# A change to a kernel

A Trainium2 kernel in raw Bass. Each change is traced through the code before it is run; then its result is given, and at the end why.

## The inputs

From the reference program:

~~~python
D_MODEL = 1024
BATCH = 1
SEQ = 1024
DEPTH = 2
N_MIXERS = 2
EXPAND = 2
D_INNER = EXPAND * D_MODEL
HEAD_SIZE = 64
N_HEADS = D_INNER // HEAD_SIZE
LORA_DECAY = 64
LORA_A = 64
LORA_V = 32
N_LERP = 6
CONV_WIDTH = 3
N_RWKV = (DEPTH + 1) // 2
N_CONV = DEPTH // 2
RMS_EPS = 1e-6
GN_EPS = 64e-5
L2_EPS = 1e-12
DEPTH_2 = 1
D_MIX = D_MODEL
ATT_HEADS = 8
ATT_HEAD_DIM = 64
ATT_WIDTH = ATT_HEADS * ATT_HEAD_DIM
KV_LATENT = 128
IDX_HEADS = 8
IDX_DIM = 32
TOPK_MAX = 256
Q_BLOCK = 128
SSM_WIDTH = D_MIX - ATT_WIDTH
GROUP_CH = 16
N_GROUPS = SSM_WIDTH // GROUP_CH
STATE = 64
DT_MIN = 0.001
DT_MAX = 0.1
LN_EPS = 1e-5
DEEPNORM_ALPHA = (2 * DEPTH_2) ** 0.25
DEEPNORM_BETA = (8 * DEPTH_2) ** -0.25
SPLITS = (ATT_WIDTH, KV_LATENT, IDX_HEADS * IDX_DIM, IDX_DIM, IDX_HEADS, ATT_WIDTH, SSM_WIDTH, SSM_WIDTH)
D_IN = sum(SPLITS)
_drawn_inputs = setup_inputs
def setup_inputs(seed=0):
    out = dict(first_inputs(seed))
    for name, value in second_inputs(seed + 1).items():
        if name != "x":
            out[name + "_2"] = value
    return out
def setup_inputs(seed=0):
    import zlib
    import numpy as np
    out = dict(_drawn_inputs(seed))
    spreads = {}
    factors = {'a_w1': 4.399,
     'a_w2': 4.371,
     'a_lnw': 4.951,
     'a_lnb': 4.961,
     'b_norm': 2.926,
     'final_norm': 2.872,
     'kv_norm_g_2': 8.0,
     'w_uk_2': 3.329,
     'w_uv_2': 2.762,
     'log_dt_2': 64.0,
     'a_re_2': 64.0,
     'a_im_2': 64.0,
     'b_re_2': 64.0,
     'b_im_2': 64.0,
     'c_re_2': 64.0,
     'c_im_2': 64.0,
     'b_glu_2': 64.0,
     'ln_b_2': 5.699}
    for name, (base, spread) in spreads.items():
        noise = np.random.default_rng([zlib.crc32(name.encode()), seed]).standard_normal(out[name].shape)
        drawn = base * np.exp(spread * noise) if base else spread * noise
        out[name] = __import__('jax').numpy.asarray(drawn.astype(out[name].dtype))
    for name, factor in factors.items():
        out[name] = (out[name] * factor).astype(out[name].dtype)
    return out
~~~

## The kernel

This version passes the check below. Parts that the changes do not touch are left out, as marked.

~~~python
import math
from contextlib import ExitStack
import concourse.bass as bass
from concourse import mybir
F32 = mybir.dt.float32
F32R = mybir.dt.float32r
ACT = mybir.ActivationFunctionType
ALU = mybir.AluOpType
P = 128
SEQ = 1024
D = 1024
DI = 2048
ND = D // P
NF = DI // P
HEAD = 64
HALF = 512
NHALF = SEQ // HALF
CH = 64
NCH = 4
PASS = NCH * CH
NPASS = HALF // PASS
CONV = 3
LORA = 64
RMS_EPS = 1e-6
GN_EPS = 64e-5
# ... lines 26 to 35 left out
        self.nc.all_engine_barrier()
def build_constants(nc, sb, block, s, scratch, base):
    k = dict(base)
# ... lines 39 to 45 stand in the diff
    def _(pool):
        count = [0]
        def step(ins):
            count[0] += 1
            ins.then_inc(s["const_step"], 1)
            pool.wait_ge(s["const_step"], count[0])
        def select(t, compare, base, pattern, mult, fill, blocks=None):
            v = t[:, :] if blocks is None else t[:, :].rearrange("p (a b) -> p a b", b=blocks)
            step(nc.gpsimd.affine_select(out=v, in_=v, compare_op=compare, fill=fill, base=base,
                                         pattern=pattern, channel_multiplier=mult))
        step(nc.gpsimd.memset(k["ident"][:, :], 0.0))
# ... lines 57 to 63 left out
        def by_head(name, src):
            for hd in range(2):
                r = slice(hd * HEAD, (hd + 1) * HEAD)
                step(nc.gpsimd.tensor_copy(k[name][r, :], src[r, r]))
# ... lines 68 to 70 left out
        step(nc.gpsimd.tensor_tensor(work[:, :], k["ident"][:, :], work[:, :], ALU.add))
# ... lines 72 to 76 left out
        step(nc.gpsimd.tensor_scalar(work[:, :], k["b16"][:, :], -1.0, 0.0, ALU.mult, ALU.add))
        select(work, ALU.is_ge, -1, [[1, P]], -1, 0.0)
        by_head("neg16u", work)
        step(nc.gpsimd.tensor_scalar(work[:, :], k["b16"][:, :], -1.0, 0.0, ALU.mult, ALU.add))
        select(work, ALU.is_ge, -1, [[-1, P]], 1, 0.0)
        by_head("neg16l", work)
        step(nc.gpsimd.tensor_tensor(work[:, :], k["b16"][:, :], k["b32"][:, :], ALU.subtract))
        select(work, ALU.is_ge, -1, [[-1, P]], 1, 0.0)
        by_head("neg32l", work)
        step(nc.gpsimd.tensor_tensor(work[:, :], k["b32"][:, :], k["b64"][:, :], ALU.subtract))
# ... lines 87 to 93 stand in the diff
def rwkv_block(nc, d, x1t, base):
    with ExitStack() as ctx:
        def sb(name, shape, dt=F32):
            return ctx.enter_context(nc.sbuf_tensor("a_" + name, shape, dt))
        s = Semaphores(nc, "a_")
        bank = [ctx.enter_context(nc.psum_tensor(f"a_bank{i}", [P, HALF], F32)) for i in range(8)]
# ... lines 100 to 109 left out
        yT = sb("yT", [P, NF, HALF])
        wt = sb("wt", [P, 4, ND, P])
        wo = [wt[:, 2 * i:2 * i + 2, :, :].rearrange("p a b c -> p (a b) c") for i in range(2)]
# ... lines 113 to 119 stand in the diff
            pair[i]["AR"] = sb(f"p{i}_AR", [P, NCH, 2, CH])
            pair[i]["pc"] = sb(f"p{i}_pc", [P, NVEC])
        trs = sb("trs", [P, 4, NCH, CH])
        tr = {n: trs[:, i, :, :] for i, n in enumerate("ABVK")}
        xtok = sb("xtok", [P, PASS // P, D])
        sc = {n: sb("sc_" + n, [P, NCH, CH]) for n in ("Arb", "Aak", "Ark", "M32", "M64")}
        iv1, iv2, pr12 = (sb(n, [P, 2, NCH, CH]) for n in ("iv_1", "iv_2", "pr_12"))
        iv = {"S1": iv1[:, 0, :, :], "E1": iv1[:, 1, :, :], "S2": iv2[:, 0, :, :], "E2": iv2[:, 1, :, :], "X": sb("iv_X", [P, NCH, CH])}
# ... lines 128 to 134 stand in the diff
        lwa1 = sb("lwa1", [P, ND, 2 * LORA])
        lwa1m = sb("lwa1m", [P, ND, 2 * LORA])
        ends = sb("ends", [P, 4, HALF])
        rows1 = ends[:, 0, 0:P]
        rows2 = ends[:, 0, P:2 * P]
        osb = [ends[:, i, :] for i in range(2)]
        resid = [ends[:, 2 + i, :] for i in range(2)]
        sqt = [t["y"], t["ysq"]]
        xx = [t["yn"], t["sg"]]
# ... lines 144 to 147 left out
        with nc.Block() as block:
            k = build_constants(nc, sb, block, s, [ends[:, 1, i * P:(i + 1) * P] for i in range(4)], base)
            @block.sync
            def _(sp):
                for i, n in enumerate(VEC):
                    src = d[n][0] if n != "a_rk" else d[n][0].rearrange("h n -> (h n)")
                    sp.dma_start(rows1[i * NF:(i + 1) * NF, :], src.rearrange("(r c) -> r c", c=P)).then_inc(s["rows"], 16)
                sp.dma_start(rows2[0:ND, :], d["a_norm"][0].rearrange("(r c) -> r c", c=P)).then_inc(s["rows"], 16)
                sp.dma_start(rows2[ND:7 * ND, :], d["a_mu"][0].rearrange("j (r c) -> (j r) c", c=P)).then_inc(s["rows"], 16)
# ... lines 157 to 159 left out
            def _(pe):
                pe.wait_ge(s["rows"], 16 * (len(VEC) + 2))
                pe.wait_ge(s["const"], 1)
                nv, nd = len(VEC) * NF, 7 * ND
                nc.tensor.transpose(bank[0][:, 0:nv], rows1[0:nv, :], k["ident"][0:nv, 0:nv]).then_inc(s["pg"], 1)
# ... lines 165 to 171 stand in the diff
                nc.vector.memset(S_all[:, :, :], 0.0)
                nc.vector.memset(lwa2[:, :, :], 0.0).then_inc(s["lwa2_zero"], 1)
                nc.vector.memset(S4[:, 0, :], 0.0).then_inc(s["prk"], 1)
                nc.vector.memset(S4[:, 1, :], 0.0).then_inc(s["pv"], 1)
                nc.vector.memset(S4[:, 2, :], 0.0).then_inc(s["bv"], 1)
                nc.vector.memset(S4[:, 3, :], 0.0).then_inc(s["xT"], 1)
                nc.vector.memset(S4[:, 4, :], 0.0).then_inc(s["bdR"], 1)
# ... lines 179 to 190 left out
            def _(act):
                act.wait_ge(s["const"], 1)
                nc.scalar.activation(t["y"][:, 0:1], k["ident"][:, 0:1], ACT.Copy).then_inc(s["bonus_out"], 1)
                nc.scalar.activation(t["ysq"][:, 0:1], k["ident"][:, 0:1], ACT.Copy).then_inc(s["resid"], 2)
        HEADS = [slice(i * HEAD, (i + 1) * HEAD) for i in range(2)]
# ... lines 196 to 208 left out
        with nc.Block() as block:
# ... lines 210 to 239 left out
            def _(pe):
                mm, ident = nc.tensor.matmul, k["ident"]
                def before(ps, h):
                    pe.wait_ge(s["xtok"], 16 * ps + 16)
                    pe.wait_ge(s["dve_pass"], ps + 1)
                    pe.wait_ge(s["osb"], h * ND + 2)
# ... lines 246 to 249 left out
                    for c in range(ND):
                        pe.wait_ge(s["sq"], ps * ND + c + 1)
                        mm(bank[0][:, 0:PASS], k["ones"][:, :], sqt[c % 2][:, :], start=(c == 0), stop=(c == ND - 1)).then_inc(s["sq_used"], 1)
                    m = ps * NF
                    pe.wait_ge(s["wk"], (m + 1) * 48)
                    for c in range(ND):
                        pe.wait_ge(s["xx"], ps * ND + c + 1)
                        h_c, first, last = hT[:, c, 1:PASS + 1], c == 0, c == ND - 1
                        mm(bank[3][:, 0:PASS], lwa1[:, c, :], h_c, start=first, stop=False)
                        mm(bank[3][:, 0:PASS], lwa1m[:, c, :], xx[c % 2][:, :], start=False, stop=last).then_inc(s["lwa_used"], 1)
# ... lines 260 to 263 left out
                def at_tiles():
                    pe.wait_ge(s["const"], 1)
                def columns_of(o, src, col):
                    for c in range(NCH):
                        for rows in HEADS:
                            r = mm(o[rows, c:c + 1], src[rows, c * CH:(c + 1) * CH], col[rows, 0:1], start=True, stop=True)
                    return r
                def rows_of(o, col):
                    for c in range(NCH):
                        for rows in HEADS:
                            r = mm(o[rows, c * CH:(c + 1) * CH], col[rows, c:c + 1].to_broadcast([HEAD, CH]), ident[rows, rows], start=True, stop=True)
                    return r
                def by_head(o, lhs, src):
                    for rows in HEADS:
                        r = mm(o[rows, :], lhs[rows, 0:HEAD], src[rows, :], start=True, stop=True)
                    return r
                def low_rank(m):
# ... lines 281 to 283 left out
                    mm(bank[0][:, PASS:], lwa2[:, 1, :], hwa[:, :], start=True, stop=True).then_inc(s["pwa"], 1)
# ... lines 285 to 299 left out
                def gate(m, lo, hi):
                    if lo == 0:
                        pe.wait_ge(s["wg"], (m + 1) * 16)
                        pe.wait_ge(s["gs"], m + 1)
# ... lines 304 to 306 left out
                def vals(m, lo, hi, bk=1):
                    if lo == 0:
                        pe.wait_ge(s["wv"], (m + 1) * 16)
                        if bk == 1:
                            pe.wait_ge(s["k2"], m + 1)
# ... lines 312 to 314 left out
                def key_norm(m):
                    there = pe.compute_val(m + 1)
                    at_tiles()
                    pe.wait_ge(s["ksq"], there)
                    columns_of(bank[6], t["ksq"], base["ones"]).then_inc(s["pss"], 1)
                def key_norm_out(m):
                    there = pe.compute_val(m + 1)
                    at_tiles()
                    pe.wait_ge(s["rn"], there)
                    rows_of(bank[6], col4["rinv"]).then_inc(s["prinv"], 1)
                def bonus_sum(m, e):
                    there = pe.compute_val(m + 1)
# ... lines 327 to 347 stand in the diff
                    gate(m, 0, ND)
                    receptance(m, 0, ND)
# ... lines 350 to 352 left out
                def step(n, par, p, q, m, p_before=None):
                    bdt, e2 = pair[par], pair[1 - par]
                    ready = pe.compute_val(n + 1)
                    def quad(bk, lhs, rhs, wide=CH, at=0):
                        for c in range(NCH):
# ... lines 358 to 367 stand in the diff
                            what(m, lo, hi)
                    A, R = bdt["AR"][:, :, 0, :], bdt["AR"][:, :, 1, :]
                    V = bdt["v"][:, :].rearrange("p (c n) -> p c n", n=CH)
                    AR = bdt["AR"][:, :, :, :].rearrange("p c w t -> p c (w t)")
                    two = pe.compute_val(n + 2)
                    at_tiles()
                    pe.wait_ge(s["bd"], two)
                    quad(3, bdt["B"], AR, 2 * CH).then_inc(s["N"], 1)
                    quad(4, A, bdt["B"]).then_inc(s["Mm"], 1)
                    two = pe.compute_val(n + 2)
                    at_tiles()
                    pe.wait_ge(s["bonus_out"], two)
                    quad(5, bdt["K"], AR, 2 * CH).then_inc(s["Aak"], 1)
                    chained = pe.compute_val(n * NCH + 1)
                    at_tiles()
                    pe.wait_ge(s["Sc"], chained)
# ... lines 384 to 391 stand in the diff
                    fill(keys, 0, 2)
                    at_tiles()
                    pe.wait_ge(s["S1E1"], ready)
# ... lines 395 to 402 stand in the diff
                    pe.wait_ge(s["Arb_out"], ready)
                    quad(3, iv["E2"], iv["X"]).then_inc(s["pX2"], 1)
                    at_tiles()
                    pe.wait_ge(s["trAB_out"], ready)
# ... lines 407 to 413 stand in the diff
                    pe.wait_ge(s["S4E4"], ready)
                    quad(2, iv["S1"], iv["E1"]).then_inc(s["pE8"], 1)
                    at_tiles()
# ... lines 417 to 419 left out
                    at_tiles()
# ... lines 421 to 425 left out
                    at_tiles()
                    pe.wait_ge(s["X8"], ready)
# ... lines 428 to 434 stand in the diff
                    merged = pe.compute_val(2 * n + 1)
                    at_tiles()
# ... lines 437 to 439 left out
                    at_tiles()
                    pe.wait_ge(s["X32"], ready)
                    quad(4, sc["M64"], iv["X"])
                    turn(4, iv["X"], PASS).then_inc(s["pZY"], 1)
                    at_tiles()
                    pe.wait_ge(s["trVK_out"], ready)
                    quad(7, sc["Aak"], tr["V"]).then_inc(s["pW0"], 1)
# ... lines 447 to 461 left out
                    quad(4, iv["X"], pr["W0"], at=PASS).then_inc(s["pP12"], 1)
                    fill(vals, 2, 5)
                    def heads(bk, at, c, lhs, rhs, start, stop):
                        for rows in HEADS:
                            r = mm(bank[bk][rows, at + c * CH:at + (c + 1) * CH], lhs[rows, c, :], rhs[rows, c, :], start=start, stop=stop)
                        return r
                    at_tiles()
                    pe.wait_ge(s["P12"], ready)
                    quad(3, pr["P1"], tr["B"]).then_inc(s["pG"], 1)
                    if m is not None:
                        unit = pe.compute_val(m + 2)
                        at_tiles()
                        pe.wait_ge(s["bd"], unit)
# ... lines 475 to 482 left out
                    quad(5, pr["P1"], sc["Arb"]).then_inc(s["pR"], 1)
                    fill(vals, 5, ND)
                    if m is not None:
                        gated = pe.compute_val(m + 2)
                        at_tiles()
                        pe.wait_ge(s["gs"], gated)
                    at_tiles()
                    pe.wait_ge(s["G"], ready)
                    for c in range(NCH):
                        if c:
                            states = pe.compute_val(n * NCH + c + 1)
# ... lines 494 to 510 stand in the diff
                            n = h * ND + j * 2 + i
                            pe.wait_ge(s["dve_pass"], (h + 1) * NPASS + 1)
                            pe.wait_ge(s[f"wo{i}"], 16 * (h * (ND // 2) + j) + 16)
                            pe.wait_ge(s["osb"], n + 1)
                            for c in range(NF):
                                mm(bank[i][:, :], wo[i][:, c, :], yT[:, c, :], start=(c == 0), stop=False)
                            pe.wait_ge(s["resid"], n + 3)
                            for b in range(HALF // P):
                                r = mm(bank[i][:, b * P:(b + 1) * P], resid[i][:, b * P:(b + 1) * P], ident[:, :], start=False, stop=(b == HALF // P - 1))
# ... lines 520 to 522 left out
            def _(act):
                a = nc.scalar.activation
                def before(ps, h):
                    act.wait_ge(s["dve_pass"], ps + 1)
                    for i in range(2):
                        act.wait_ge(s[f"x1t{i}"], 16 * (h * (ND // 2)) + 16)
                    for c in range(ND):
# ... lines 530 to 533 left out
                        a(sqt[c % 2][:, :], bank[c][:, 0:PASS], ACT.Square).then_inc(s["sq"], 1)
                    act.wait_ge(s["msq"], ps + 1)
                    a(t["var"][:, :], t["var"][:, :], ACT.Sqrt).then_inc(s["rms"], 1)
# ... lines 537 to 539 left out
                def rates(m, e):
                    act.wait_ge(s["pwa"], m + 1)
                    act.wait_ge(s["pc"], m + 1)
                    act.wait_ge(s["bd"], m + 1)
                    a(t["sg"][:, :], bank[0][:, 0:PASS], ACT.Tanh, bias=e["pc"][:, HW0:HW0 + 1], scale=0.5).then_inc(s["tw"], 1)
                    a(t["as"][:, :], bank[0][:, PASS:], ACT.Tanh, bias=e["pc"][:, HA0:HA0 + 1], scale=0.5).then_inc(s["ta"], 1)
                def decays(m, e):
# ... lines 547 to 549 left out
                    a(t["eN"][:, :], t["Ls"][:, :], ACT.Exp, scale=DECAY).then_inc(s["eLN"], 1)
                def keys(m, e):
                    act.wait_ge(s["pk"], m + 1)
                    a(t["ksq"][:, :], bank[1][:, 0:PASS], ACT.Square, scale=e["pc"][:, KK:KK + 1]).then_inc(s["ksq"], 1)
                    a(t["kk"][:, :], bank[1][:, 0:PASS], ACT.Copy, scale=e["pc"][:, KK:KK + 1]).then_inc(s["kr"], 1)
                def vals(m, e, bk=1):
                    act.wait_ge(s["pv"], m + 2)
                    act.wait_ge(s["bv"], m + 1)
                    a(e["v"][:, :], bank[bk][:, 0:PASS], ACT.Copy).then_inc(s["vcp"], 1)
                def bonus(m, e):
                    act.wait_ge(s["pbon"], m + 1)
                    a(e["bon"][:, :], bank[5][:, 0:PASS], ACT.Copy).then_inc(s["bonus_out"], 1)
                def gate(m, e):
                    act.wait_ge(s["pg"], m + 2)
                    act.wait_ge(s["tail"], m + 1)
                    a(e["gs"][:, :], bank[2][:, 0:PASS], ACT.Tanh, scale=0.5).then_inc(s["tg"], 1)
                def first(m, par, p, ps):
# ... lines 567 to 573 left out
                def step(n, par, p, q, m, p_before=None):
                    e = pair[1 - par]
                    def copy(tile, bk, done, scale=1.0):
# ... lines 577 to 592 stand in the diff
                    copy_two(iv2, 2, "S2E2")
                    act.wait_ge(s["pE4"], ready)
                    act.wait_ge(s["X1"], ready)
                    copy_two(iv1, 7, "S4E4")
                    if m is not None:
# ... lines 598 to 600 left out
                    if m is not None:
# ... lines 602 to 609 left out
                    copy(pr["W0"], 7, "W0c")
                    if m is not None:
                        bonus(m, e)
                        gate(m, e)
                    act.wait_ge(s["pP12"], ready)
                    copy_two(pr12, 4, "P12", scale=-1.0)
# ... lines 616 to 624 stand in the diff
                            n = h * ND + j * 2 + i
                            act.wait_ge(s["dve_pass"], (h + 1) * NPASS + 1)
                            act.wait_ge(s["xres"], 16 * h + 16)
                            act.wait_ge(s["pout"], n + 1)
                            a(resid[i].rearrange("p (b n) -> p b n", n=P), xres[:, :, bass.ds((j * 2 + i) * P, P)], ACT.Copy).then_inc(s["resid"], 1)
                        for i in range(2):
                            n = h * ND + j * 2 + i
                            act.wait_ge(s["osb"], n + 3)
                            nc.scalar.dma_start(x1t[bass.ds((j * 2 + i) * P, P), bass.ds(h * HALF, HALF)], osb[i]).then_inc(s[f"x1t{i}"], 16)
                loops(act, before, first, step, after)
# ... lines 635 to 637 left out
            def _(pool):
# ... lines 639 to 643 left out
                def before(ps, h):
                    for c in range(ND):
# ... lines 646 to 650 left out
                        if c:
                            pool.wait_ge(s["xx"], n)
                        else:
# ... lines 654 to 660 stand in the diff
                        root(n - 1)
                    if m is not None:
                        bonus(m, pair[1 - par])
                    else:
                        root(n)
                loops(pool, before, lambda m, par, p, ps: bonus(m, pair[par]), step, lambda h: None)
            @block.vector
            def _(v):
                tt, ts, stt = nc.vector.tensor_tensor, nc.vector.tensor_scalar, nc.vector.scalar_tensor_tensor
                def before(ps, h):
                    v.wait_ge(s["dve_pass"], ps + 1)
                    v.wait_ge(s["sq_used"], (ps + 1) * ND)
                    v.wait_ge(s["sq"], (ps + 1) * ND)
                    ts(t["var"][:, :], bank[0][:, 0:PASS], 1.0 / D, RMS_EPS, ALU.mult, ALU.add).then_inc(s["msq"], 1)
                    v.wait_ge(s["rms"], ps + 1)
                    nc.vector.reciprocal(t["var"][:, :], t["var"][:, :]).then_inc(s["rs"], 1)
# ... lines 677 to 695 left out
                def rates(m, e):
                    v.wait_ge(s["tw"], m + 1)
                    ts(t["sg"][:, :], t["sg"][:, :], 0.5, 0.5, ALU.mult, ALU.add).then_inc(s["sgw"], 1)
                    v.wait_ge(s["sgw"], m + 1)
                    nc.vector.tensor_tensor_scan(t["Ls"][:, :], k["chunk_keep"][:, :], t["sg"][:, :], 0.0, ALU.mult, ALU.add).then_inc(s["Ls"], 1)
                    v.wait_ge(s["ta"], m + 1)
                    ts(t["as"][:, :], t["as"][:, :], 0.5, 0.5, ALU.mult, ALU.add).then_inc(s["asig"], 1)
                    v.wait_ge(s["Ls"], m + 1)
                    tt(t["eLp"][:, :], t["Ls"][:, :], t["sg"][:, :], ALU.subtract).then_inc(s["Lp"], 1)
                    v.wait_ge(s["asig"], m + 1)
                    v.wait_ge(s["pc"], m + 1)
                    ts(t["k2"][:, :], t["as"][:, :], e["pc"][:, KA:KA + 1], e["pc"][:, OMKA:OMKA + 1], ALU.mult, ALU.add).then_inc(s["kf"], 1)
# ... lines 708 to 711 left out
                def keys(m, e):
                    v.wait_ge(s["kf"], m + 1)
                    v.wait_ge(s["kr"], m + 1)
                    tt(t["k2"][:, :], bank[1][:, 0:PASS], t["k2"][:, :], ALU.mult).then_inc(s["k2"], 1)
                    tt(t["as"][:, :], t["as"][:, :], t["kk"][:, :], ALU.mult).then_inc(s["ka"], 1)
# ... lines 717 to 719 left out
                    tt(t["as"][:, :], t["as"][:, :], t["eN"][:, :], ALU.mult).then_inc(s["kan"], 1)
                    v.wait_ge(s["k2"], m + 1)
                    by_chunk(e["K"], t["k2"], t["eN"])
                def bonus_keys(m, e):
                    v.wait_ge(s["prk"], m + 2)
                    stt(e["bon"][:, :], bank[0][:, 0:PASS], e["pc"][:, RK:RK + 1], t["k2"][:, :], ALU.mult, ALU.mult).then_inc(s["rkp"], 1)
                    side_by_side(e, 1, bank[0][:, 0:PASS], e["eL"]).then_inc(s["bdR"], 1)
                def clamp(m):
                    v.wait_ge(s["pss"], m + 1)
                    ts(col4["ss"][:, :], bank[6][:, 0:NCH], L2_EPS * L2_EPS, None, ALU.max).then_inc(s["ssm"], 1)
                    v.wait_ge(s["ssm"], m + 1)
                    nc.vector.reciprocal(col4["rinv"][:, :], col4["ss"][:, :]).then_inc(s["rn"], 1)
                def unit_keys(m, e):
                    v.wait_ge(s["prinv"], m + 1)
                    v.wait_ge(s["kan"], m + 1)
                    tt(e["B"][:, :, :].rearrange("p c n -> p (c n)"), bank[6][:, 0:PASS], t["as"][:, :], ALU.mult).then_inc(s["bd"], 1)
                def gate(m, e):
                    v.wait_ge(s["tg"], m + 1)
                    ts(e["gs"][:, :], e["gs"][:, :], 0.5, 0.5, ALU.mult, ALU.add).then_inc(s["sgg"], 1)
                    v.wait_ge(s["sgg"], m + 1)
                    tt(e["gs"][:, :], bank[2][:, 0:PASS], e["gs"][:, :], ALU.mult).then_inc(s["gs"], 1)
                def first(m, par, p, ps):
# ... lines 742 to 747 left out
                    unit_keys(m, e)
                    gate(m, e)
                def step(n, par, p, q, m, p_before=None):
# ... lines 751 to 765 stand in the diff
                        v.wait_ge(s["ybv"], n + 1)
                        v.wait_ge(s["gs"], n + 2)
                        o = yT[:, bass.ds(p, 1), bass.ds(q * PASS, PASS)].rearrange("p o n -> p (o n)")
                        tt(o, t["yn"][:, :], e["gs"][:, :], ALU.mult).then_inc(s["tail"], 1)
                    def four(bk):
                        return bank[bk][:, 0:PASS].rearrange("p (c n) -> p c n", n=CH)
                    def same(mask):
                        return k[mask][:, :].unsqueeze(1).to_broadcast([P, NCH, CH])
                    def masked(tile, bk, mask):
                        return tt(tile[:, :, :], four(bk), same(mask), ALU.mult)
# ... lines 776 to 780 left out
                    def masked_heads(tile, bk, w, mask):
                        src = bank[bk][:, :].rearrange("p (c w t) -> p c w t", c=NCH, w=2)
                        return tt(tile[:, :, :], src[:, :, w, :], same(mask), ALU.mult)
                    v.wait_ge(s["N"], ready)
# ... lines 785 to 790 stand in the diff
                    masked(sc["M32"], 4, "neg32l")
                    masked(sc["M64"], 4, "neg64l").then_inc(s["M64"], 1)
                    v.wait_ge(s["Aak"], ready)
# ... lines 794 to 800 stand in the diff
                    if m is not None:
                        rates(m, e2)
                    add_to_x("X4", "pX4", "X2")
                    if p_before is not None:
                        tail(n - 1, e2, p_before)
                    add_to_x("X8", "pX8", "X4")
                    if m is not None:
                        keys(m, e2)
                        bonus_keys(m, e2)
                    v.wait_ge(s["Sc"], n * NCH + 1)
                    v.wait_ge(s["py"], n + 1)
                    ts(S4[:, 0, :], S_all[:, bass.ds(p, 1), :].rearrange("p o n -> p (o n)"), 1.0, None, ALU.mult).then_inc(s["Sload"], 1)
# ... lines 813 to 823 left out
                    tt(pr["G"][:, :, :], same("diag"), four(3), ALU.add).then_inc(s["G"], 1)
                    v.wait_ge(s["pH"], ready)
                    tt(pr["H"][:, :, :], four(6), ends(), ALU.mult).then_inc(s["H"], 1)
                    v.wait_ge(s["pR"], ready)
                    tt(e["AR"][:, :, 1, :], e["AR"][:, :, 1, :], four(5), ALU.add).then_inc(s["R"], 1)
                    v.wait_ge(s["H"], ready)
                    for c in range(NCH):
                        v.wait_ge(s["pS"], n * NCH + c + 1)
                        stt(S4[:, c + 1, :], bank[7][:, c * CH:(c + 1) * CH], e["eL"][:, (c + 1) * CH - 1:(c + 1) * CH], pr["H"][:, c, :], ALU.mult, ALU.add).then_inc(s["Sc"], 1)
                    v.wait_ge(s["Sc"], (n + 1) * NCH + 1)
# ... lines 834 to 839 stand in the diff
                def after(h):
                    with v.Fori(0, ND // 2) as j:
                        for i in range(2):
# ... lines 843 to 845 left out
                            nc.vector.tensor_copy(osb[i], bank[i][:, :]).then_inc(s["osb"], 1)
                loops(v, before, first, step, after)
        s.give_back()
def conv_block(nc, d, x1t, xT, base):
    with ExitStack() as ctx:
        def sb(name, shape, dt=F32):
            return ctx.enter_context(nc.sbuf_tensor("b_" + name, shape, dt))
        s = Semaphores(nc, "b_")
        bank = [ctx.enter_context(nc.psum_tensor(f"b_bank{i}", [P, HALF], F32)) for i in range(6)]
# ... lines 855 to 867 left out
        rows = sb("rows", [P, P])
        cols = sb("cols", [P, 2 * ND + CONV * NF])
# ... lines 870 to 889 left out
        def norm_act(act, tag):
            for c in range(ND):
# ... lines 892 to 895 left out
                nc.scalar.activation(sq[c % 2][:, :], xT[:, c, :], ACT.Square).then_inc(s["sq" + tag], 1)
# ... lines 897 to 904 left out
        with nc.Block() as block:
            @block.sync
            def _(sp):
                for i, v in enumerate((d["b_norm"][0], d["final_norm"])):
                    sp.dma_start(rows[i * ND:(i + 1) * ND, :], v.rearrange("(r c) -> r c", c=P)).then_inc(s["rows"], 16)
                sp.dma_start(rows[2 * ND:nrow, :], d["b_conv"][0].rearrange("j (r c) -> (j r) c", c=P)).then_inc(s["rows"], 16)
# ... lines 911 to 925 left out
            def _(pe):
                pe.wait_ge(s["rows"], 48)
                nc.tensor.transpose(bank[0][:, 0:nrow], rows[0:nrow, :], base["ident"][0:nrow, 0:nrow]).then_inc(s["cols"], 1)
                for i in range(4):
                    nc.tensor.transpose(bank[4][:, 0:nrow], rows[0:nrow, :], base["ident"][0:nrow, 0:nrow]).then_inc(s[f"p{i}"], 1)
                nc.tensor.transpose(bank[4][:, 0:nrow], rows[0:nrow, :], base["ident"][0:nrow, 0:nrow]).then_inc(s["pout"], 2)
# ... lines 932 to 951 left out
            def _(act):
                norm_act(act, "1")
                def round_h(h, c):
                    act.wait_ge(s["ht"], h * ND + c + 1)
                    act.wait_ge(s["p3"], h * NF + 1)
                    nc.scalar.activation(hR[:, c, :], ht[c % 2][:, :], ACT.Copy).then_inc(s["hR"], 1)
                def round_weights(h, f, i):
# ... lines 959 to 961 left out
                    nc.scalar.activation(wR[:, i, :, :], w[:, i, :, :], ACT.Copy).then_inc(s[f"wR{i}"], 1)
                def chunk(h, f, more):
# ... lines 964 to 966 left out
                    nc.scalar.activation(c_sb[:, :], bank[0][:, :], ACT.Copy).then_inc(s["out0"], 1)
# ... lines 968 to 971 left out
                    nc.scalar.activation(acc[:, :], cu[:, 0:HALF], ACT.Copy, scale=tap[:, 0:1]).then_inc(s["tap0"], 1)
# ... lines 973 to 982 left out
                    nc.scalar.activation(yR[:, bass.ds(f, 1), :].rearrange("p o n -> p (o n)") if more else yR[:, f, :], y[:, :], ACT.Copy).then_inc(s["yR"], 1)
# ... lines 984 to 1013 left out
            def _(v):
# ... lines 1015 to 1023 left out
                def normed(h, c):
                    n = h * ND + c
                    if n >= 2:
                        v.wait_ge(s["hL"], n - 1)
                    stt(ht[c % 2][:, :], xT[:, c, tokens(h)], cols[:, c:c + 1], rs[:, tokens(h)], ALU.mult, ALU.mult).then_inc(s["ht"], 1)
# ... lines 1029 to 1101 left out
GRP, STATES, GCH = 32, 64, 16
# ... lines 1103 to 1107 left out
IH, IDIM = 8, 32
# ... lines 1109 to 1127 left out
def s5_block(nc, d, xT, base, mixed, latent, gate_a):
    w_in = d["w_in_2"][0].rearrange("(k q) n -> q k n", q=P)
    with ExitStack() as outer:
        y2 = outer.enter_context(nc.sbuf_tensor("s_y2", [P, SUB, SSM], F32))
        with ExitStack() as ctx:
            def sb(name, shape, dt=F32):
                return ctx.enter_context(nc.sbuf_tensor("s_" + name, shape, dt))
# ... lines 1135 to 1159 left out
            dg = sp1("dg", [GCH, GRP])
# ... lines 1161 to 1193 left out
                            m = nc.tensor.transpose(bank[2 + i][:, b * P:(b + 1) * P], t[:, b, :], base["ident"][:, :])
                        m.then_inc(s["cT"], 1)
                    pe.wait_ge(s["ldd"], 16)
                    nc.tensor.transpose(bank[4][0:GCH, 0:GRP], dr[:, :], base["ident"][0:GRP, 0:GRP]).then_inc(s["dT"], 1)
                    pe.wait_ge(s["pw"], 1)
                    for i in range(NK):
                        m = nc.tensor.transpose(wide[:, i * GRP:(i + 1) * GRP], pw[:, i, :], base["ident"][0:GRP, 0:GRP])
# ... lines 1201 to 1322 left out
                            m = nc.tensor.transpose(turned[:, g * P:(g + 1) * P], u4[:, g, :, :].rearrange("p i c -> p (i c)"), base["ident"][:, :])
# ... lines 1324 to 1326 left out
                            m = nc.tensor.transpose(turned_b[:, g * P:(g + 1) * P], stb[:, g, :, :].rearrange("p i c -> p (i c)"), base["ident"][:, :])
# ... lines 1328 to 1427 left out
        with ExitStack() as ctx:
            def sb(name, shape, dt=F32):
                return ctx.enter_context(nc.sbuf_tensor("g_" + name, shape, dt))
            s = Semaphores(nc, "g_")
            bank = [ctx.enter_context(nc.psum_tensor(f"g_bank{i}", [P, SEQ], F32)) for i in range(4)]
            NE = SSM // P
# ... lines 1434 to 1436 left out
            rows = sb("rows", [2 * NE, P])
# ... lines 1438 to 1441 left out
            sg = sb("sg", [P, SEQ])
# ... lines 1443 to 1458 left out
                    nc.tensor.transpose(bank[3][:, 0:2 * NE], rows[:, :], base["ident"][0:2 * NE, 0:2 * NE]).then_inc(s["bT"], 1)
# ... lines 1460 to 1464 left out
                            m = nc.tensor.transpose(bank[j % 2][:, e * P:(e + 1) * P], y2[:, j, e * P:(e + 1) * P], base["ident"][:, :])
# ... lines 1466 to 1534 left out
def attention_block(nc, d, xT, base, mixed, latent, gaT):
    with ExitStack() as ctx:
        def sb(name, shape, dt=F32):
            return ctx.enter_context(nc.sbuf_tensor("t_" + name, shape, dt))
# ... lines 1539 to 1550 left out
        with ExitStack() as sub:
# ... lines 1552 to 1557 left out
            sg = sb2("sg", [P, SEQ])
# ... lines 1559 to 1571 left out
                        m = nc.tensor.transpose(big[1][:, b * P:(b + 1) * P], latent[:, 3, b * P:(b + 1) * P], base["ident"][:, :])
# ... lines 1573 to 1575 left out
                        m = nc.tensor.transpose(po[1][:, h * P:(h + 1) * P], wuk[:, 2 * h:2 * h + 2, :].rearrange("p a b -> p (a b)"), base["ident"][:, :])
# ... lines 1577 to 1594 left out
                        m = nc.tensor.transpose(tp[:, b * P:(b + 1) * P], cT[:, b * P:(b + 1) * P], base["ident"][:, :])
# ... lines 1596 to 1630 left out
        with ExitStack() as sub:
# ... lines 1632 to 1650 left out
            with nc.Block() as block:
                @block.tensor
                def _(pe):
# ... lines 1654 to 1660 left out
                    def index(k):
                        b, h = divmod(k, IH)
                        pe.wait_ge(s["pT"], k + 1)
                        rows = slice((h % 4) * IDIM, (h % 4 + 1) * IDIM)
# ... lines 1665 to 1667 left out
                    def turn(k):
                        pe.wait_ge(s["exp"], k + 1)
                        if k:
                            pe.wait_ge(s["pT"], k)
                            pe.wait_ge(s["rl"], min(k, ISLOTS))
                        for j in range(k // AH + 1):
                            m = nc.tensor.transpose(tp[:, j * P:(j + 1) * P], sm[k % 2][:, j * P:(j + 1) * P], base["ident"][:, :])
                        m.then_inc(s["tr"], 1)
# ... lines 1676 to 1693 left out
                            m = nc.tensor.transpose(po[1][:, j * P:(j + 1) * P], att[:, j * P:(j + 1) * P], base["ident"][:, :])
# ... lines 1695 to 1780 left out
                def _(v):
# ... lines 1782 to 1797 left out
                    def choose(b, h):
                        sc = score[b % 2][:, 0:keys(b)]
# ... lines 1800 to 1833 left out
        def sb(name, shape, dt=F32):
            return ctx.enter_context(nc.sbuf_tensor("o_" + name, shape, dt))
        s = Semaphores(nc, "o_")
        bank = [ctx.enter_context(nc.psum_tensor(f"o_bank{i}", [P, D], F32)) for i in range(2)]
# ... lines 1838 to 1933 left out
~~~

## The check

Each version is built for the chip and then run in the instruction-level simulator with its race detector on. The run must end, and the outputs must be finite and agree with the reference within bounds. A version can fail by a data race, a semaphore race, a deadlock, NaN or inf, wrong values, a read of memory that it has not written, or a refusal by the build. The simulator fills memory that was never written with NaN and refuses most reads of bytes that still belong to an earlier tile. The race detector takes semaphore waits and drains, with what follows from them, as order. Queue order serves between TensorE's matmuls and transposes, except in the row-tile case below; on another engine it does not order a compute instruction's write after an earlier compute instruction's read, whatever the distance. It also counts as data races, when nothing orders them, two engines on one PSUM bank and 32-partition quadrant, reads included; two matmuls from different row tiles of one tiling mode into one bank and quadrant; and two Pool instructions in which different Q7 cores both read or both write the same 16 partitions, the cores being counted from each operand's start partition. A wait on an engine's compute instruction covers its earlier compute instructions. Most reads of SBUF or PSUM bytes last written under another tensor's name are refused, padding included.

## Change 1, to the kernel above

~~~diff
--- before.py
+++ after.py
@@ -39,7 +39,6 @@
     per_head = ("diag", "center", "upper_incl", "upper", "neg16u", "neg16l", "neg32l", "neg64l")
     k.update((n, sb("const_" + n, [P, CH], F32)) for n in per_head)
     k["minus_half"] = sb("const_minus_half", [P, 1], F32)
-    k["mean_col"] = sb("const_mean_col", [P, 1], F32)
     k.update((n, scratch[i]) for i, n in enumerate(("b16", "b32", "b64", "work")))
     k["chunk_keep"] = sb("const_chunk_keep", [P, PASS], F32)
     @block.gpsimd
@@ -87,7 +86,6 @@
         select(work, ALU.is_ge, -1, [[-1, P]], 1, 0.0)
         by_head("neg64l", work)
         step(nc.gpsimd.memset(k["minus_half"][:, :], -0.5))
-        step(nc.gpsimd.memset(k["mean_col"][:, :], 1.0 / HEAD))
         step(nc.gpsimd.memset(k["chunk_keep"][:, :], 1.0))
         nc.gpsimd.memset(k["chunk_keep"][:, 0:PASS:CH], 0.0).then_inc(s["const"], 1)
     return k
@@ -113,7 +111,7 @@
         lwa2 = sb("lwa2", [2 * LORA, 2, P])
         hwa = sb("hwa", [2 * LORA, PASS])
         w_rows, a_rows = slice(0, LORA), slice(LORA, 2 * LORA)
-        t = {n: sb("t_" + n, [P, PASS]) for n in ("sg", "Ls", "eN", "eLp", "as", "ksq", "kk", "k2", "y", "ysq", "var", "yn", "yc")}
+        t = {n: sb("t_" + n, [P, PASS]) for n in ("sg", "Ls", "eN", "eLp", "as", "ksq", "kk", "k2", "y", "ysq", "var", "yn")}
         pair = [{n: sb(f"p{i}_{n}", [P, PASS]) for n in ("eL", "v", "bon", "gs")} for i in range(2)]
         for i in range(2):
             pair[i].update((n, sb(f"p{i}_{n}", [P, NCH, CH])) for n in "BK")
@@ -128,7 +126,8 @@
         iv["Z"], iv["Y"] = iv["S1"], iv["E1"]
         pr = {n: sb("pr_" + n, [P, NCH, CH]) for n in ("W0", "G", "H")}
         pr["P1"], pr["P2"] = pr12[:, 0, :, :], pr12[:, 1, :, :]
-        col4 = {n: sb("c4_" + n, [P, NCH]) for n in ("var", "rstd", "ss", "rinv")}
+        col4 = {n: sb("c4_" + n, [P, NCH]) for n in ("sum", "var", "rstd", "ss", "rinv")}
+        dg = sb("dg", [P, NCH, CH])
         ln = sb("ln", [P, 2])
         S4 = sb("S4", [P, NCH + 1, CH])
         S_all = sb("S_all", [P, NF, CH])
@@ -165,7 +164,7 @@
                 nc.tensor.transpose(bank[1][:, 0:nd], rows2[0:nd, :], k["ident"][0:nd, 0:nd]).then_inc(s["pout"], 2)
             @block.vector
             def _(v):
-                first = [("x1t0", 16), ("x1t1", 16), ("osb", 2), ("bd", 1), ("gs", 1), ("Yout", 1), ("dve_pass", 1), ("tail", 2), ("Sc", 1), ("py", 1)]
+                first = [("x1t0", 16), ("x1t1", 16), ("osb", 2), ("bd", 1), ("gs", 1), ("Yout", 1), ("dve_pass", 1), ("tail", 2), ("Sc", 1), ("py", 1), ("prs", 1), ("var", 1)]
                 first = [(s[name], count) for name, count in first]
                 for i, (sem, count) in enumerate(first):
                     nc.vector.memset(iv["X"][:, 0, i:i + 1], 0.0).then_inc(sem, count)
@@ -327,21 +326,14 @@
                     at_tiles()
                     pe.wait_ge(s["rkp"], there)
                     by_head(bank[5][:, 0:PASS], base["ones"], e["bon"]).then_inc(s["pbon"], 1)
-                def center(n):
-                    there = pe.compute_val(n + 2)
-                    at_tiles()
-                    pe.wait_ge(s["Yout"], there)
-                    by_head(bank[6][:, 0:PASS], k["center"], t["y"]).then_inc(s["pyc"], 1)
-                def variance(n):
+                def normed(n):
                     there = pe.compute_val(n + 1)
                     at_tiles()
-                    pe.wait_ge(s["ysq"], there)
-                    columns_of(bank[6], t["ysq"], k["mean_col"]).then_inc(s["pvar"], 1)
-                def deviation(n):
-                    there = pe.compute_val(n + 1)
-                    at_tiles()
-                    pe.wait_ge(s["rstd"], there)
-                    rows_of(bank[6][:, PASS:], col4["rstd"]).then_inc(s["prs"], 1)
+                    pe.wait_ge(s["diag"], there)
+                    for c in range(NCH):
+                        for rows in HEADS:
+                            r = mm(bank[6][rows, c * CH:(c + 1) * CH], t["y"][rows, c * CH:(c + 1) * CH], dg[rows, c, :], start=True, stop=True)
+                    r.then_inc(s["prs"], 1)
                 def first(m, par, p, ps):
                     low_rank(m)
                     pe.wait_ge(s["xg"], ps * ND + ND)
@@ -358,10 +350,10 @@
                             for rows in HEADS:
                                 r = mm(bank[bk][rows, at + c * wide:at + (c + 1) * wide], lhs[rows, c, :], rhs[rows, c, :], start=True, stop=True)
                         return r
-                    def turn(bk, src, at=0):
+                    def turn(bk, src, at=0, by=k["diag"]):
                         for c in range(NCH):
                             for rows in HEADS:
-                                r = mm(bank[bk][rows, at + c * CH:at + (c + 1) * CH], src[rows, c, :], ident[rows, rows], start=True, stop=True)
+                                r = mm(bank[bk][rows, at + c * CH:at + (c + 1) * CH], src[rows, c, :], by[rows, :], start=True, stop=True)
                         return r
                     def fill(what, lo, hi):
                         if m is not None:
@@ -384,8 +376,6 @@
                     pe.wait_ge(s["vcp"], ready)
                     turn(7, A)
                     turn(7, bdt["B"], PASS).then_inc(s["trAB"], 1)
-                    if p_before is not None:
-                        center(n - 1)
                     if m is not None:
                         low_rank(m)
                         pe.wait_ge(s["vcp"], n + 1)
@@ -395,8 +385,6 @@
                     pe.wait_ge(s["Yout"], ready)
                     quad(2, iv["E1"], iv["S1"])
                     quad(2, iv["S1"], iv["E1"], at=PASS).then_inc(s["pE2"], 1)
-                    if p_before is not None:
-                        variance(n - 1)
                     fill(keys, 2, 6)
                     at_tiles()
                     pe.wait_ge(s["S2E2"], ready)
@@ -407,7 +395,7 @@
                     quad(7, iv["E2"], iv["S2"])
                     quad(7, iv["S2"], iv["E2"], at=PASS).then_inc(s["pE4"], 1)
                     if p_before is not None:
-                        deviation(n - 1)
+                        normed(n - 1)
                     fill(keys, 6, ND)
                     fill(receptance, 0, 2)
                     at_tiles()
@@ -428,7 +416,7 @@
                     pe.wait_ge(s["M64"], ready)
                     quad(4, sc["M32"], iv["X"])
                     turn(4, iv["X"], PASS).then_inc(s["pZY"], 1)
-                    turn(7, V)
+                    turn(7, V, by=k["center"])
                     turn(7, bdt["K"], PASS).then_inc(s["trVK"], 1)
                     if m is not None:
                         key_norm(m)
@@ -494,17 +482,15 @@
                             at_tiles()
                             pe.wait_ge(s["Sc"], states)
                         heads(7, 0, c, pr["G"], S4, True, True).then_inc(s["pS"], 1)
-                        heads(2, 0, c, tr["V"], sc["Ark"], True, False)
-                        heads(2, 0, c, pr["P2"], sc["Arb"], False, False)
+                        heads(2, 0, c, sc["Ark"], tr["V"], True, False)
+                        heads(2, 0, c, sc["Arb"], pr["P2"], False, False)
                         if c == 0:
                             at_tiles()
                             pe.wait_ge(s["R"], ready)
-                        o = heads(2, 0, c, S4, R, False, True)
+                        o = heads(2, 0, c, R, S4, False, True)
                     o.then_inc(s["py"], 1)
                     if m is None:
-                        center(n)
-                        variance(n)
-                        deviation(n)
+                        normed(n)
                 def after(h):
                     with pe.Fori(0, ND // 2) as j:
                         for i in range(2):
@@ -577,16 +563,9 @@
                         return a(tile[:, :, :].rearrange("p a b -> p (a b)"), bank[bk][:, 0:PASS], ACT.Copy, scale=scale).then_inc(s[done], 1)
                     def copy_two(tiles, bk, done, scale=1.0):
                         return a(tiles[:, :, :, :].rearrange("p w a b -> p (w a b)"), bank[bk][:, :], ACT.Copy, scale=scale).then_inc(s[done], 1)
-                    def squares(n):
-                        act.wait_ge(s["pyc"], n + 1)
-                        act.wait_ge(s["tail"], n + 2)
-                        a(t["yc"][:, :], bank[6][:, 0:PASS], ACT.Copy)
-                        a(t["ysq"][:, :], bank[6][:, 0:PASS], ACT.Square).then_inc(s["ysq"], 1)
                     ready = n + 1
                     act.wait_ge(s["trAB"], ready)
                     copy_two(trs[:, 0:2, :, :], 7, "trAB_out")
-                    if p_before is not None:
-                        squares(n - 1)
                     if m is not None:
                         rates(m, e)
                     act.wait_ge(s["pE2"], ready)
@@ -616,9 +595,13 @@
                     if m is not None:
                         vals(m, e)
                     act.wait_ge(s["py"], n + 2)
+                    act.wait_ge(s["prs"], n + 1)
+                    act.wait_ge(s["var"], n + 1)
+                    for c in range(NCH):
+                        cols = slice(c * CH, (c + 1) * CH)
+                        o = a(t["ysq"][:, cols], bank[2][:, cols], ACT.Square, accum_out=col4["sum"][:, c:c + 1])
+                    o.then_inc(s["ysq"], 1)
                     a(t["y"][:, :], bank[2][:, 0:PASS], ACT.Copy).then_inc(s["Yout"], 1)
-                    if m is None:
-                        squares(n)
                 def after(h):
                     with act.Fori(0, ND // 2) as j:
                         for i in range(2):
@@ -654,7 +637,7 @@
                             pool.wait_ge(s["bv"], ps * NF + 1)
                         nc.gpsimd.tensor_tensor(xx[c % 2][:, :], hT[:, c, 0:PASS], hT[:, c, 1:PASS + 1], ALU.subtract).then_inc(s["xx"], 1)
                 def root(n):
-                    pool.wait_ge(s["var"], n + 1)
+                    pool.wait_ge(s["var"], n + 2)
                     nc.gpsimd.tensor_tensor(col4["rstd"][:, :], col4["var"][:, :], k["minus_half"][:, :].to_broadcast([P, NCH]), ALU.pow).then_inc(s["rstd"], 1)
                 def step(n, par, p, q, m, p_before=None):
                     if p_before is not None:
@@ -751,15 +734,17 @@
                     ready = n + 1
                     e, e2 = pair[par], pair[1 - par]
                     def spread(n):
-                        v.wait_ge(s["pvar"], n + 1)
-                        ts(col4["var"][:, :], bank[6][:, 0:NCH], GN_EPS, None, ALU.add).then_inc(s["var"], 1)
+                        v.wait_ge(s["ysq"], n + 1)
+                        ts(col4["var"][:, :], col4["sum"][:, :], 1.0 / HEAD, GN_EPS, ALU.mult, ALU.add).then_inc(s["var"], 1)
+                    def scales(n):
+                        v.wait_ge(s["rstd"], n + 1)
+                        v.wait_ge(s["prs"], n + 1)
+                        tt(dg[:, :, :], same("diag"), col4["rstd"][:, :].unsqueeze(2).to_broadcast([P, NCH, CH]), ALU.mult).then_inc(s["diag"], 1)
                     def tail(n, e, p):
                         ts(ln[:, :], pcols[:, LNW:LNB + 1, bass.ds(p, 1)].rearrange("p a o -> p (a o)"), 1.0, None, ALU.mult).then_inc(s["ln"], 1)
-                        v.wait_ge(s["prs"], n + 1)
-                        tt(t["yn"][:, :], bank[6][:, PASS:], t["yc"][:, :], ALU.mult).then_inc(s["yn"], 1)
+                        v.wait_ge(s["prs"], n + 2)
                         v.wait_ge(s["ln"], n + 1)
-                        v.wait_ge(s["yn"], n + 1)
-                        ts(t["yn"][:, :], t["yn"][:, :], ln[:, 0:1], ln[:, 1:2], ALU.mult, ALU.add).then_inc(s["ynw"], 1)
+                        ts(t["yn"][:, :], bank[6][:, 0:PASS], ln[:, 0:1], ln[:, 1:2], ALU.mult, ALU.add).then_inc(s["ynw"], 1)
                         v.wait_ge(s["ynw"], n + 1)
                         v.wait_ge(s["bv"], n + 2)
                         tt(t["yn"][:, :], t["yn"][:, :], e["bon"][:, :], ALU.add).then_inc(s["ybv"], 1)
@@ -785,6 +770,8 @@
                     masked_heads(iv["S1"], 3, 0, "neg16u").then_inc(s["S1"], 1)
                     v.wait_ge(s["Mm"], ready)
                     masked(iv["E1"], 4, "neg16l").then_inc(s["S1E1"], 1)
+                    if p_before is not None:
+                        spread(n - 1)
                     v.wait_ge(s["S1"], ready)
                     tt(iv["X"][:, :, :], iv["S1"][:, :, :], same("diag"), ALU.add).then_inc(s["X1"], 1)
                     masked_heads(sc["Arb"], 3, 1, "upper_incl").then_inc(s["Arb_out"], 1)
@@ -794,7 +781,7 @@
                     masked_heads(sc["Aak"], 5, 0, "upper")
                     masked_heads(sc["Ark"], 5, 1, "upper_incl").then_inc(s["Ark_out"], 1)
                     if p_before is not None:
-                        spread(n - 1)
+                        scales(n - 1)
                     if m is not None:
                         columns(m, e2, p + 1)
                     add_to_x("X2", "pX2", "X1")
@@ -834,6 +821,7 @@
                     ts(S_all[:, bass.ds(p, 1), :].rearrange("p o n -> p (o n)"), S4[:, NCH, :], 1.0, None, ALU.mult).then_inc(s["Ssave"], 1)
                     if m is None:
                         spread(n)
+                        scales(n)
                         tail(n, e, p)
                         v.wait_ge(s["tail"], n + 3)
                         nc.vector.memset(t["sg"][:, 0:1], 0.0).then_inc(s["dve_pass"], 1)
~~~

### Trace

1. The diff, hunk by hunk:
- Constants: `mean_col` and its memset go.
- Tiles: `t_yc` goes; `c4_sum` [P, 4] and `dg` [P, 4, 64] come.
- Setup: `prs` and `var` each get one initial increment.
- PE: `center`, `variance` and `deviation` become `normed`, which writes bank 6 columns 0:256.
- PE: `turn` takes `by`, default `k["diag"]`; V is turned by `k["center"]` into bank 7.
- PE: the three bank 2 products per chunk swap operands; the `m is None` tail calls `normed(n)`.
- ACT: `squares` goes; four Squares with `accum_out` precede the Copy to `t["y"]`, with new waits on `prs` and `var`.
- Pool: `root` waits `var` n+2.
- DVE: `spread` reads `sum`, `scales` writes `dg`, and `tail` reads bank 6 columns 0:256 after `prs` n+2.

2. Is the algebra kept? `turn(7, V, by=k["center"])` gives V[ch, tok].T @ center, which is tokens by centred channels. W0, P1/P2, H and the state are linear in tr V, and `S_all` starts at 0.0, so every term of y is centred along its value channels. Swapping to `sc["Ark"], tr["V"]`, `sc["Arb"], pr["P2"]` and `R, S4` gives [token, channel] per head and chunk. The bonus goes through `e["v"]`, which stays uncentred. The mean removal is thus kept.

3. Is the scale right? The accumulation runs over 64 columns, which are the channels of one token; `1.0 / HEAD` and `GN_EPS` follow, then pow -0.5. `dg[rows, c, :]` is diag times rstd on the token row. `mm(..., t["y"][rows, cols], dg[rows, c, :])` gives [channel, token], scaled per token. `ln` is per channel, so the `ts` from bank 6 is correct.

4. Are the operands legal? `dg`'s inputs are both SBUF and start at partition 0. ACT reads fp32 PSUM and writes SBUF, and the Trainium skill's ScalarE page gives ACTIVATE an accumulator output. The two heads write partitions 0:64 and 64:128 of bank 6, so their quadrants differ. `k["diag"]` and `k["center"]` are [P, 64] tiles listed in `per_head`; the lines filling those two are left out. In space, 1024 bytes of `yc` are traded for 1024 of `dg`, plus a few bytes, so growth is negligible.

5. Could a count deadlock? At n=0, ACT waits `prs` 1 and `var` 1, both met by the setup memsets. Its Squares raise `ysq` to 1 and the Copy raises `Yout` from 1 to 2. At n=1, DVE `spread(0)` waits `ysq` 1 and makes `var` 2; Pool `root(0)` waits 2 and makes `rstd` 1; `scales(0)` waits `rstd` 1 and `prs` 1 and makes `diag` 1; PE `normed(0)` waits `diag` 1 and makes `prs` 2. `tail(0)` waits `prs` 2. ACT later in step 1 waits `prs` 2 and `var` 2, which are both there. A middle trip n=7 has the same form with 8s. No cycle appears.

6. Are the small tiles overwritten early? `sum` is rewritten after ACT's `var` n+1, when `spread(n-1)` has read it. `dg` is rewritten after `prs` n+1, when `normed(n-1)` is complete. `col4["var"]` is rewritten after DVE passed `rstd` for the previous unit. `root(n)` rewrites `rstd` after `var` n+2, issued behind `scales(n-1)` on DVE and covering it. All of these are ordered.

7. Bank 6: does `key_norm(m)` meet `tail(n-1)`'s read? PE waits `X8` before that point, and DVE issues the X8 add after `tail`, so the wait covers the read. `normed(n-1)` comes after `diag`, which DVE raises behind the earlier H and `unit_keys` reads. At the pass end, PE waits `dve_pass` before the next `first`, and `tail(n)` precedes that increment.

8. Removed waits: `center(n)` held `pe.wait_ge(s["Yout"], n + 2)`. `normed(n)` reads `t["y"]` but waits only `s["diag"]` n+1. Who orders the Copy into `t["y"]` before it?
In step n with `p_before` set, PE has already executed `pe.wait_ge(s["Yout"], ready)`, value n+1, before `quad(2, iv["E1"], iv["S1"])`. With the initial 1, unit n-1's Copy makes exactly n+1. `normed(n-1)` stands later on PE, so the steady path is covered.

9. The last unit of a pass, `m is None`, has n=15 for the first pass (NF=16). PE issues bank 2's last product with `py`, then goes straight into `normed(15)`, waiting `diag` 16. The latest `Yout` value PE has waited for is 16, from unit 14's Copy; unit 15's Copy makes it 17.
The chain to `diag` 16 is: ACT Squares raise `ysq` 16; DVE `spread(15)` raises `var` 17; Pool `root(15)` raises `rstd` 16; DVE `scales(15)` raises `diag` 16.
On ACT, `o.then_inc(s["ysq"], 1)` precedes `a(t["y"][:, :], bank[2][:, 0:PASS], ACT.Copy).then_inc(s["Yout"], 1)`. A wait met by the Square covers instructions up to it, not the later Copy. DVE's `prs` 16 concerns `normed(14)`. `at_tiles` is used beside `const` only, and the printed PE lines between `py` and `normed(n)` hold no other wait.

10. Could something else close it? The DVE lines before `spread(n)` wait on H, pS, Sc and R products, none of which comes after unit 15's Copy. Pool waits only `var`. So `t["y"]` is written by ACT and read by PE with no order. The Copy would probably finish first in time, since the chain crosses DVE, Pool and DVE, but time is not order. The PSUM page likewise has increments fire on completion of the instruction they are attached to; this one hangs on the Square.

11. Remaining reuse of `t["y"]` at the pass end: the next `sqt` write waits `dve_pass`, raised after `tail(15)` waited `prs` 17, so the PE read is over.

12. Weighing: values, counts, space and the steady path should hold. The fault found is the missing order between unit 15's Copy to `t["y"]` and `normed(15)` on PE. It is present at every pass end whatever the schedule and first met at the end of the first pass. The forecast is a data race on `t["y"]`.

Verdict before the run: it fails with a data race (chance of passing: 8 in 100).

### Result

The version failed with a data race.

~~~text
RaceCondition: Single-core race (core 0)
READ(a_t_y) without proper synchronization with prior op WRITE(a_t_y) which is Activation instruction #405, but this READ is only synchronized with Activation instructions through #404.
Prior Instruction I-2523 : ACT Activation out=[dt.float32@a_t_y_set:[[256, 128], [1, 256]]] in=[dt.float32@a_bank2_set:[[512, 128], [1, 256]], 0, 1, 0] func=ActivationFunctionType.Copy  update:S[a_Yout]++1
Current Instruction I-2098 :  PE Matmult wait:S[a_diag]>=R[PE_tmp_354] out=[dt.float32@a_bank6_set:[[512, 64], [1, 64]]] in=[dt.float32@a_dg_set:[[256, 64], [1, 64]], dt.float32@a_t_y_set:[[256, 64], [1, 64]]] start_tensor_calc=True stop_tensor_calc=True tile_size=(64, 64) tile_position=(0, 0) 
~~~

## Trying a fix

Steps 9 and 10 found this fault. The READ of `a_t_y` is PE's I-2098 in `normed`, waiting `a_diag`; the unsynchronized WRITE is the Copy I-2523, Activation instruction #405, which raises `a_Yout`. The `diag` chain reaches only #404, before that Copy.

~~~diff
--- before.py
+++ after.py
@@ -331,4 +331,7 @@
                     at_tiles()
                     pe.wait_ge(s["diag"], there)
+                    copied = pe.compute_val(n + 2)
+                    at_tiles()
+                    pe.wait_ge(s["Yout"], copied)
                     for c in range(NCH):
                         for rows in HEADS:
~~~

`Yout` starts at 1, so unit n's Copy makes n+2 and the new wait covers the write at each pass end. Inside a pass that count was already awaited. The Copy needs only `prs` n+1, raised by the previous unit, so no cycle arises; the next `Yout` increment needs `prs` n+2, raised after this wait. The cost is one computed value, as the removed `center` had. What remains is a fault hidden behind the race, in left-out lines or values. Chance of passing: 85 in 100.

The patched version passed the check.

The run confirms the order on the Copy, and no second fault shows. The patch cures the fault; the patched version was not run on a chip. It gives up the overlap of `normed(n)` with that Copy at a pass end. The wait could also stand in the `m is None` branch alone.

"The Copy needs only `prs` n+1" is false: ACT also waits `py` n+2 and `var` n+1 before it, both met without `normed(n)`.

## Why change 1 failed

The deciding rule is the check's: a wait on an engine's compute instruction covers that instruction and its earlier compute instructions, not a later one. Before the change, `center(n)` waited `Yout` n+2, which is the Copy itself, ahead of its read of `t["y"]`.

The PSUM page has increments fire when their own instruction completes, so a chip has no order either. The Copy would probably finish before the DVE, Pool, DVE chain; harm there is unclear and not run.

The trace in hindsight. The forecast was right, by the true cause. Steps 8 to 10 decided it, and their finding holds. Step 9's words that `at_tiles` is used beside `const` only are wrong: the helper is itself one wait, on `const`, and it stands before waits on many other semaphores. Recounting `prs`, `var`, `rstd`, `diag` and `Yout` gives the trace's values.

Step 2's "W0, P1/P2, H and the state are linear in tr V" rested for P1 on a left-out line; the printed uses of P1 in G and R suggest it carries no V. Step 4 left the filling of `diag` and `center` to unprinted lines. The patched version's pass settles, for the check, the doubts on centring, accumulation, counts and bank 6.

To carry over. When a change removes a stage together with its wait on the compute instruction that writes a buffer, check that the replacement wait descends from that write or from a later compute instruction on the same engine, not only from an earlier one, and check the last unit of a pass apart from the steady loop.
